# A change to a kernel

A Trainium2 kernel in raw Bass. Each change is traced through the code before it is run; then its result is given, and at the end why.

## The inputs

From the reference program:

~~~python
D_MODEL = 1024
BATCH = 1
SEQ = 1024
DEPTH = 1
CHUNK = 64
GDN_HEADS = 4
GDN_DK = 128
GDN_DV = 128
GDN_QK = GDN_HEADS * GDN_DK
GDN_VW = GDN_HEADS * GDN_DV
CONV_K = 4
FX_HEADS = 8
FX_DH = 64
FX_W = FX_HEADS * FX_DH
Q_BLOCK = 128
PEER_HEADS = 8
PEER_NKEYS = 128
PEER_DKEY = 256
PEER_TOPK = 16
PEER_NEXPERTS = PEER_NKEYS * PEER_NKEYS
PEER_TOKEN_BLOCK = 128
DEEPNORM_ALPHA = (2.0 * DEPTH) ** 0.25
DEEPNORM_BETA = (8.0 * DEPTH) ** -0.25
IN_SIZES = (GDN_QK, GDN_QK, GDN_VW, GDN_VW, GDN_HEADS, GDN_HEADS, FX_W, FX_W, FX_W, FX_HEADS, D_MODEL, D_MODEL)
IN_WIDTH = sum(IN_SIZES)
IN_VALUE_SEGMENTS = (2, 8)
kernel_name = 'hybrid_gdn_fox_peer_deepnorm'
_drawn_inputs = setup_inputs
def setup_inputs(seed: int = 0) -> dict:
    key = jax.random.key(seed)
    ks = jax.random.split(key, 20)
    f32 = jnp.float32
    L = DEPTH
    beta = DEEPNORM_BETA
    col_scale = np.ones((IN_WIDTH,), np.float32)
    off = np.cumsum((0,) + IN_SIZES)
    for seg in IN_VALUE_SEGMENTS:
        col_scale[off[seg]:off[seg + 1]] = beta
    nrm = jax.random.normal
    x = nrm(ks[0], (BATCH, SEQ, D_MODEL), f32)
    w_in = nrm(ks[1], (L, D_MODEL, IN_WIDTH), f32) * (D_MODEL ** -0.5) * jnp.asarray(col_scale)
    gdn_conv_w = nrm(ks[2], (L, CONV_K, 2 * GDN_QK + GDN_VW), f32) * (CONV_K ** -0.5)
    gdn_a_log = jnp.log(jax.random.uniform(ks[3], (L, GDN_HEADS), f32, 1.0, 16.0))
    dt = jnp.exp(jax.random.uniform(ks[4], (L, GDN_HEADS), f32, math.log(1e-3), math.log(1e-1)))
    gdn_dt_bias = dt + jnp.log(-jnp.expm1(-dt))
    gdn_norm_w = 1.0 + 0.02 * nrm(ks[5], (L, GDN_DV), f32)
    fox_f_bias = 2.0 + 0.1 * nrm(ks[6], (L, FX_HEADS), f32)
    w_out_gdn = nrm(ks[7], (L, GDN_VW, D_MODEL), f32) * (GDN_VW ** -0.5) * beta
    w_out_fox = nrm(ks[8], (L, FX_W, D_MODEL), f32) * (FX_W ** -0.5) * beta
    w_o = nrm(ks[9], (L, D_MODEL, D_MODEL), f32) * (D_MODEL ** -0.5) * beta
    ln1_g = 1.0 + 0.02 * nrm(ks[10], (L, D_MODEL), f32)
    ln1_b = 0.02 * nrm(ks[11], (L, D_MODEL), f32)
    peer_wq = nrm(ks[12], (L, D_MODEL, PEER_HEADS * PEER_DKEY), f32) * (D_MODEL ** -0.5)
    peer_keys = nrm(ks[13], (L, PEER_HEADS, 2, PEER_NKEYS, PEER_DKEY // 2), f32) * ((PEER_DKEY // 2) ** -0.5)
    peer_u = nrm(ks[14], (L, PEER_NEXPERTS, D_MODEL), f32) * (D_MODEL ** -0.5)
    peer_v = nrm(ks[15], (L, PEER_NEXPERTS, D_MODEL), f32) * beta
    ln2_g = 1.0 + 0.02 * nrm(ks[16], (L, D_MODEL), f32)
    ln2_b = 0.02 * nrm(ks[17], (L, D_MODEL), f32)
    return {'x': x, 'w_in': w_in, 'gdn_conv_w': gdn_conv_w, 'gdn_a_log': gdn_a_log, 'gdn_dt_bias': gdn_dt_bias, 'gdn_norm_w': gdn_norm_w, 'fox_f_bias': fox_f_bias, 'w_out_gdn': w_out_gdn, 'w_out_fox': w_out_fox, 'w_o': w_o, 'ln1_g': ln1_g, 'ln1_b': ln1_b, 'peer_wq': peer_wq, 'peer_keys': peer_keys, 'peer_u': peer_u, 'peer_v': peer_v, 'ln2_g': ln2_g, 'ln2_b': ln2_b}
def setup_inputs(seed=0):
    import zlib
    import numpy as np
    out = dict(_drawn_inputs(seed))
    spreads = {}
    factors = {'gdn_norm_w': 4.391, 'fox_f_bias': 35.928, 'ln2_g': 8.16, 'ln2_b': 8.214}
    for name, (base, spread) in spreads.items():
        noise = np.random.default_rng([zlib.crc32(name.encode()), seed]).standard_normal(out[name].shape)
        drawn = base * np.exp(spread * noise) if base else spread * noise
        out[name] = __import__('jax').numpy.asarray(drawn.astype(out[name].dtype))
    for name, factor in factors.items():
        out[name] = (out[name] * factor).astype(out[name].dtype)
    return out
~~~

## The kernel

This version passes the check below. Parts that the changes do not touch are left out, as marked.

~~~python
import concourse.bass as bass
from concourse import mybir
from contextlib import ExitStack
F32 = mybir.dt.float32
U32 = mybir.dt.uint32
ALU = mybir.AluOpType
ACT = mybir.ActivationFunctionType
AX = mybir.AxisListType
D = 1024
SEQ = 1024
P = 128
KB = D // P
T = 256
NB = SEQ // T
TT = T // P
NT = SEQ // P
GH = 4
FH = 8
FD = 64
PH = 8
TOPK = 16
SEL = PH * TOPK
ALPHA = 2.0 ** 0.25
NEG = -3.0e38
ROWS = 96
BETA0, FOX0 = 32, 64
LEVELS = 6
MA = (FH // 2) * 2 * TT
# ... lines 29 to 34 stand in the diff
         [("prod", c)] + [v for l in range(LEVELS) for v in [("lev", LEVELS * c + l)] + ([("og", c - 1)] if c and l == 1 else [])]
         + [("wu", c), ("ws", c), ("o", c)]] + [("og", TT - 1)]
ATTEND = [("att", m) for m in range(MA + 1)] + [("ot", 0)]
MERGE = [("mix", i) for i in range(8)] + [("wo", i) for i in range(2 * TT)] + [("ln", tt) for tt in range(TT)]
CHOOSE = [u for i in range(PH) for u in (("top", 2 * i), ("top", 2 * i + 1), ("cand", i), ("sel", i))] + [("idx", 0)]
def order():
    early = [("sm", 0)] + [("conv", c) for c in range(13)] + [("rT", 0)]
    beside = [u for u in PROJECT if u not in early] + [u for m in range(MA + 1) for u in (("att", m), ("ato", m))]
    gates = [("lev", LEVELS * (TT - 1) + l) for l in range(1, LEVELS)] + [(kind, TT - 1) for kind in ("ws", "o", "og")]
    units = [(kind, 0, i) for kind, i in early]
    done = 0
    for n, (kind, i) in enumerate(DELTA):
        units.append((kind, 0, i))
        upto = (n + 1) * len(beside) // len(DELTA)
        here, done = beside[done:upto], upto
        if (kind, i) in gates:
            m = 2 * gates.index((kind, i))
            half = (len(here) + 1) // 2
            here = here[:half] + [("gt", m)] + here[half:] + [("gt", m + 1)]
        units += [(k, 0, j) for k, j in here]
    units += [(kind, 0, i) for kind, i in ATTEND[-1:] + MERGE]
    for b in range(NB):
        if b:
            units += [(kind, b, i) for kind, i in DELTA + ATTEND + MERGE]
        after = PROJECT if b + 1 < NB else []
        done = 0
        for n, (kind, i) in enumerate(CHOOSE):
            units.append((kind, b, i))
            upto = min(len(after), max(0, (n - 1) * len(after) // (len(CHOOSE) - 4)))
            units += [(k, b + 1, j) for k, j in after[done:upto]]
            done = max(done, upto)
        assert done == len(after)
    return units
UNITS = order()
SHARE = {"sm": 8.0, "conv": 3.5, "z": 5.0, "rT": 1.5, "fqk": 3.5, "fv": 5.0, "prod": 18.0, "lev": 5.0, "wu": 4.0,
         "ws": 3.0, "o": 4.0, "og": 8.0, "att": 4.0, "ot": 4.0, "mix": 9.0, "wo": 6.0, "ln": 9.0,
         "top": 3.5, "cand": 6.5, "sel": 6.5, "idx": 3.0}
def share(kind, b):
    return SHARE[kind] * (1.0 + 0.7 * b if kind == "att" else 1.0)
def pace():
    first = UNITS.index(("idx", 0, 0))
    last = UNITS.index(("idx", NB - 1, 0))
    alone = UNITS.index(("top", NB - 1, 0))
    total = sum(share(kind, b) for kind, b, i in UNITS[first + 1:alone])
    dots, toks = [0], [0]
    ready, run, lately = 0, 0.0, 0
    for n, (kind, b, i) in enumerate(UNITS):
        if kind == "sel":
            ready, lately = T * b + TOPK * i, 0
        if kind == "idx" and b:
            ready = T * (b + 1)
        if n == first + 1:
            ready, base = T, dots[-1]
        lately += 1
        if n <= first:
            want = max(0, ready - TOPK) + round(TOPK * lately / 7) if ready else 0
# ... lines 91 to 147 left out
def item_loads():
    count, value = {}, {}
    for b in range(NB):
        merge = [("mix", i) for i in range(8)] if b else [("gt", i) for i in range(8)] + [("mo", i) for i in range(8)]
        for name, n in PITEMS + merge + [("wo", 0), ("wo", 1)] + [("pq", n) for n in range(16)]:
            half, q, _ = home(name, n)
# ... lines 154 to 157 left out
def build(nc, x, xT, w_qkv, w_z, w_sm, w_fqk, w_fv, w_mix, w_out, w_pq, conv_w, bias96, alog96,
          norm_w, ln, eu, ev, out):
    ctx = ExitStack()
    with ctx:
# ... lines 162 to 185 left out
        alog_c = sb("alog_c", [ROWS, 1])
        fcarry = sb("fcarry", [P, 1])
        eps_l2 = sb("eps_l2", [P, 1])
        normB = sb("normB", [P, P])
        ln2B = sb("ln2B", [P, 2, D])
        iota16 = sb("iota16", [P, TOPK])
        wslot = sb("wslot", [P, 2, 4096])
        eidx = sb("eidx", [P, 2 * TT, PH, TOPK], U32)
        idxT = sb("idxT", [P, 2 * TT, P], U32)
        gate = sb("gate", [P, 2 * TT, PH, TOPK])
        ring = sb("ring", [P, NR, D])
        h_cur = sb("h_cur", [P, 3, D])
        dots = sb("dots", [P, 2, SEL])
        wgt = sb("wgt", [P, SEL])
        wide32 = sb("wide32", [P, 32 * P])
        pst, pmv = sb("pst", [P, 2, 6]), sb("pmv", [P, 2])
        arena = sb("arena", [P, ARENA])
        class Region:
            def __init__(self, at):
                self.at = at
            def take(self, *shape, rows=P):
                n = 1
                for s in shape:
                    n *= s
                v = arena[0:rows, self.at:self.at + n]
                self.at += n
                assert self.at <= ARENA, self.at
                if len(shape) == 2:
                    v = v.rearrange("p (a b) -> p a b", a=shape[0])
                if len(shape) == 3:
                    v = v.rearrange("p (a b c) -> p a b c", a=shape[0], b=shape[1])
                return v
        r = Region(0)
        oTg = r.take(GH, T)
        rowsT = r.take(TT, ROWS)
        fqS = r.take(4, T)
        after_fq = r.at
        qkvS = r.take(12, T)
        zs = r.take(TT, 512)
        after_z = r.at
        xTs_ = r.take(KB, T)
        after_x = r.at
        sm = [r.take(T, rows=ROWS) for _ in range(6)]
        onesr = r.take(T, rows=ROWS)
        r = Region(after_x)
        fkst_ = r.take(2, T)
        acc, diag = Region(r.at).take(2, T), r.take(4, P)
        fvs_ = [r.take(512), Region(r.at).take(512)]
        raw = r.take(2, T + 3)
        rows = r.take(T, rows=ROWS)
        after_rows = r.at
        h1T = r.take(KB, T)
# ... lines 238 to 246 stand in the diff
        assert r.at <= ARENA - 2 * GH * P
        r = Region(after_z)
        nr = Region(r.at).take(8, T)
        kd, kbT, vn, qg, egB, DT, DTs, vb = (r.take(GH, P) for _ in range(8))
        sq = Region(r.at).take(8, T)
        MT, QK = r.take(GH, P), r.take(GH, P)
        X, Tm = r.take(GH, P), r.take(GH, P)
        Pm = r.take(GH, P)
        MS = r.take(2, GH, P)
        kbg, u, wT = kbT, Tm, Pm
        o = r.take(GH, P)
        colS = r.take(ROWS)
        gd, egc, be, ss, rs4 = (r.take(GH) for _ in range(5))
        r = Region(max(r.at, ARENA - 2 * GH * P))
        gB, bB = r.take(GH, P), r.take(GH, P)
        r = Region(after_fq)
        Osb_ = r.take(TT, 512)
        kh_ = r.take(2, SEQ)
        vh_ = r.take(2, SEQ // P, P)
        cB_ = r.take(2, SEQ)
        sx_ = r.take(2, SEQ)
        pT_ = r.take(SEQ // P, P)
        cBd_ = r.take(TT, P)
        oTf_ = r.take(4, T)
        nm, rsum, rinv = (sb(n, [P, 2]) for n in ("nm", "rsum", "rinv"))
        xTm_ = Region(ARENA - KB * T).take(KB, T)
        xTs0, Osb0, oTf0 = (ring[:, 2 * k:2 * k + n, :] for k, n in ((0, 2), (1, 1), (2, 1)))
        xTs0 = xTs0.rearrange("p a (k t) -> p (a k) t", t=T)
        Osb0 = Osb0.rearrange("p a (k t) -> p (a k) t", t=512)
        oTf0 = oTf0.rearrange("p a (k t) -> p (a k) t", t=T)
        fkst0, kh0 = ring[:, 5, 0:512], ring[:, 5, 512:1024]
        fvs0_, cB0 = ring[:, 6, :], ring[:, 7, 0:512]
        vh0, sx0 = ring[:, 7, 512:1024], ring[:, 8, 0:512]
        pT0, cBd0 = ring[:, 8, 512:768], ring[:, 8, 768:1024]
        fkst0, kh0, cB0, sx0 = (v.rearrange("p (a b) -> p a b", a=2) for v in (fkst0, kh0, cB0, sx0))
        pT0, cBd0 = (v.rearrange("p (a b) -> p a b", a=2) for v in (pT0, cBd0))
        vh0 = vh0.rearrange("p (a b c) -> p a b c", a=2, b=TT)
        sg0 = ring[:, 9:13, :].rearrange("p a (i k t) -> p (a i) k t", i=2, k=2)
        GB = [(B[2], B[5])] * 5 + [(B[0], B[1])] * 3
        xTs, xTm = [xTs0] + [xTs_] * (NB - 1), [xTs0] + [xTm_] * (NB - 1)
        fkst = [fkst0] + [fkst_] * (NB - 1)
        fvs = [[fvs0_[:, 0:512], fvs0_[:, 512:1024]]] + [fvs_] * (NB - 1)
        Osb, kh, vh, cB = ([a] + [v] * (NB - 1) for a, v in ((Osb0, Osb_), (kh0, kh_), (vh0, vh_), (cB0, cB_)))
        sx, pT, cBd, oTf = ([a] + [v] * (NB - 1) for a, v in ((sx0, sx_), (pT0, pT_), (cBd0, cBd_), (oTf0, oTf_)))
        PN, PF = [BY] + [B[4:6]] * (NB - 1), [BY] + [B[2:4]] * (NB - 1)
        SB = [[BY[0:1], BY[0:1]]] + [[B[0:2], B[2:4]]] * (NB - 1)
        TB = [BY[1:2]] + [B[4:6]] * (NB - 1)
        assert r.at <= ARENA - KB * T
        r = Region(after_fq)
        mixT = r.take(KB, T)
        h1 = r.take(TT, D)
        assert r.at <= after_z
        ln1B = Region(after_x).take(2, D)
        r = Region(after_rows)
# ... lines 301 to 304 left out
        s_w = [sems(f"s_w{i}_", 4) for i in range(2)]
# ... lines 306 to 323 left out
        s_gx, s_gxe, s_sel, s_iT, s_ixT = (sem(n) for n in ("s_gx", "s_gxe", "s_sel", "s_iT", "s_ixT"))
# ... lines 325 to 328 left out
        def flat(v):
            return v.rearrange("p a b -> p (a b)")
# ... lines 331 to 338 left out
        def _(sp):
            for dst, src in ((cw[:, :, :], conv_w), (bias_c[:, :], bias96), (alog_c[:, :], alog96),
                             (normB[:, :], norm_w.to_broadcast([P, P]))):
                sp.dma_start(dst, src).then_inc(s_cst, 16)
            for k in range(2):
                sp.dma_start(ln2B[:, k, :], ln[2 + k:3 + k, :].to_broadcast([P, D])).then_inc(s_cst, 16)
# ... lines 345 to 349 left out
            def fetch(name, n):
                half, q, size = home(name, n)
                src = source(name, n)
                dst = weights(name, n) if name != "sm" else weights(name, n)[:, 0:KB * ROWS]
                sp.dma_start(dst.rearrange("p (k c) -> p k c", k=src.shape[1]), src).then_inc(s_w[half][q], 16)
# ... lines 355 to 378 left out
            def gates(tile):
                for dst, r0 in ((gB, 0), (bB, BETA0)):
                    for h in range(GH):
                        sp.dma_start(dst[:, h, :], d_rows[r0 + h:r0 + h + 1, tile * P:(tile + 1) * P]
                                     .to_broadcast([P, P])).then_inc(s_gb, 16)
# ... lines 384 to 412 left out
            def forget(b, i, j):
                W, row = T * (b + 1), FOX0 + 2 * i + j
                sp.dma_start(cB[b][:, j, 0:W], d_rows[row:row + 1, 0:W].to_broadcast([P, W])).then_inc(s_cb[j], 16)
# ... lines 416 to 439 left out
            def ot(b, i):
# ... lines 441 to 443 left out
                for k in range(2):
                    sp.dma_start(ln1B[:, k, :], ln[k:k + 1, :].to_broadcast([P, D])).then_inc(s_xn, 16)
# ... lines 446 to 486 left out
            work = {"sm": sm_, "conv": conv, "z": z, "fqk": fqk, "rT": rT, "prod": prod, "wu": wu, "att": att, "gt": gt,
                    "ot": ot, "mix": mix, "wo": wo, "ln": ln_, "top": top, "cand": cand_}
# ... lines 489 to 494 left out
        def _(pool):
# ... lines 496 to 502 left out
            pool.iota(iota16[:, :], [[1, TOPK]], base=0, channel_multiplier=0, allow_small_or_imprecise_dtypes=True)
# ... lines 504 to 532 left out
            def gather_u(k):
                n, c = divmod(k, SEL)
                if c % TOPK == 0:
                    pool.wait_ge(s_sel, PH * (n // TT) + c // TOPK + 1)
                place_free(UPOS[k])
                pool.indirect_dma_start(
                    out=ring[:, UPOS[k] % NR, :], out_offset=None, in_=eu,
                    in_offset=bass.IndirectOffsetOnAxis(
                        ap=eidx[:, n % (2 * TT), c // TOPK, c % TOPK:c % TOPK + 1], axis=0),
# ... lines 542 to 560 left out
        def _(act):
            act.wait_ge(s_const, 1)
            act.wait_ge(s_cst, 16 * 6)
            act.activation(alog_c[:, :], alog_c[:, :], ACT.Exp).then_inc(s_cst2, 1)
# ... lines 565 to 584 left out
            def sm_(b, i):
                act.wait_ge(s_smE, b + 1)
                act.activation(sm[2], sm[1], ACT.Exp, scale=-1.0)
                act.activation(sm[5], sm[0], ACT.Exp, scale=-1.0).then_inc(s_smX, 1)
# ... lines 589 to 651 left out
            def prod(b, c):
                n = TT * b + c
                if c == 0:
                    for k in range(4):
                        act.wait_ge(g["ssum"], 4 * b + k + 1)
                        act.activation(flat(nr[:, 2 * k:2 * k + 2, :]), B[k][:, :], ACT.Ln, bias=eps_l2[:, :])
                    act.drain()
                    act.activation(nr, nr, ACT.Exp, scale=-0.5).then_inc(g["norm"], 1)
# ... lines 660 to 663 left out
                act.activation(egB, gB, ACT.Exp)
                act.activation(DT, DT, ACT.Exp)
                act.activation(gd, gd, ACT.Exp)
                act.activation(egc, colS[:, 0:GH], ACT.Exp).then_inc(g["exps"], 1)
            def lev(b, cl):
                c, l = divmod(cl, LEVELS)
                n = TT * b + c
                if l == 0:
# ... lines 672 to 680 left out
                    act.activation(flat(Tm), B[1][:, :], ACT.Copy).then_inc(g["t0"], 1)
                act.wait_ge(g["lp"], n * LEVELS + l + 1)
                act.activation(flat(Pm), B[4][:, :], ACT.Copy).then_inc(g["lpe"], 1)
            def wu(b, c):
                act.wait_ge(g["wu"], TT * b + c + 1)
                act.activation(flat(wT), B[1][:, :], ACT.Copy).then_inc(g["wte"], 1)
            def o_(b, c):
                act.wait_ge(g["o"], TT * b + c + 1)
                act.activation(flat(o), B[4][:, :], ACT.Copy)
# ... lines 690 to 695 left out
                act.activation(rs4, ss, ACT.Exp, scale=-0.5).then_inc(g["rt"], 1)
# ... lines 697 to 701 left out
            def att(b, m):
                if m < MA:
                    r, w = m % 2, (TT * b + m % TT + 1) * P
                    act.wait_ge(s_sc[r], (MA // 2) * b + m // 2 + 1)
                    act.activation(sx[b][:, r, 0:w], sx[b][:, r, 0:w], ACT.Exp, bias=nm[:, r:r + 1],
                                   accum_out=rsum[:, r:r + 1]).then_inc(s_ex[r], 1)
                if m:
                    nk = TT * b + (m - 1) % TT + 1
                    act.wait_ge(s_T, MA * b + m)
                    act.wait_ge(s_O, MA * b + m - 1)
                    for k0 in range(0, nk, 4):
                        k1 = min(nk, k0 + 4)
                        last = act.activation(flat(pT[b][:, k0:k1, :]), TB[b][k0 // 4][:, 0:(k1 - k0) * P], ACT.Copy)
                    last.then_inc(s_Te, 1)
            def ot(b, i):
                for tt in range(TT):
                    act.wait_ge(s_OT, TT * b + tt + 1)
                    act.activation(oTf[b][:, :, tt * P:(tt + 1) * P],
                                   B[4 + tt % 2][:, :].rearrange("p (a b) -> p a b", a=4), ACT.Copy).then_inc(s_OTe, 1)
            def gt(b, m):
                i, k = divmod(m, 2)
                act.wait_ge((s_ga, s_gb2)[k][i % 2], i // 2 + 1)
                act.activation(sg0[:, i, k, :], GB[i][k][:, 0:T], ACT.Exp, scale=-1.0).then_inc((s_sga, s_sg)[k][i % 2], 1)
            def mix(b, i):
                if b == 0:
                    return
                j, done = i % 2, 4 * b + i // 2
                act.wait_ge(s_ga[j], done + 1)
                act.wait_ge(s_mix[j], done)
                act.activation(sg[:, j, 0, :], B[3 * j][:, 0:T], ACT.Sigmoid).then_inc(s_sga[j], 1)
                act.wait_ge(s_gb2[j], done + 1)
                act.activation(sg[:, j, 1, :], B[3 * j + 2][:, 0:T], ACT.Sigmoid).then_inc(s_sg[j], 1)
            def ln_(b, tt):
                act.wait_ge(s_var, TT * b + tt + 1)
                act.activation(mv[:, 1:2], mv[:, 1:2], ACT.Sqrt).then_inc(s_std, 1)
                act.wait_ge(s_hT, TT * b + tt + 1)
                for k in range(2):
                    last = act.activation(h1T[:, 4 * k:4 * k + 4, tt * P:(tt + 1) * P],
                                          B[2 * (tt % 2) + k][:, :].rearrange("p (a b) -> p a b", a=4), ACT.Copy)
                last.then_inc(s_hTe, 1)
            def queries(it):
                act.wait_ge(s_pq, it + 1)
                act.wait_ge(s_scr, it)
                act.activation(flat(qp), B[0][:, :], ACT.Copy).then_inc(s_pqe, 1)
            def scores(it):
                act.wait_ge(s_scr, it + 1)
                act.wait_ge(s_top, it)
                act.activation(sc.rearrange("p a b c -> p (a b c)"), B[1][:, :], ACT.Copy).then_inc(s_sce, 1)
            def top(b, n):
                i, j = divmod(n, 2)
                if n == 0:
                    queries(PH * b)
                    scores(PH * b)
                elif j == 0:
                    exps(PH * b + i - 1)
                elif i + 1 < PH:
# ... lines 758 to 764 stand in the diff
            def idx(b, i):
                exps(PH * (b + 1) - 1)
                act.wait_ge(s_iT, b + 1)
                if b >= 2:
                    act.wait_ge(s_vq, (P // 4) * TT * (b - 1))
                act.activation(idxT[:, TT * b % (2 * TT):TT * b % (2 * TT) + TT, :],
                               B[0][:, 0:TT * P].rearrange("p (a b) -> p a b", a=TT), ACT.Copy).then_inc(s_ixT, 1)
            work = {"sm": sm_, "conv": conv, "z": z, "rT": rT, "fqk": fqk, "fv": fv, "prod": prod, "lev": lev, "wu": wu,
                    "o": o_, "og": og_, "att": att, "ot": ot, "gt": gt, "mix": mix, "ln": ln_, "top": top, "cand": cand_,
                    "idx": idx}
            for s, (kind, b, i) in enumerate(UNITS):
                if kind in work:
                    work[kind](b, i)
                experts(s + 1)
            for s in range(len(UNITS) + 1, len(DOTS)):
                experts(s)
        @block.vector
        def _(dve):
            dve.wait_ge(s_const, 1)
            dve.wait_ge(s_cst, 16 * 6)
            dve.wait_ge(s_cst2, 1)
            dve.tensor_scalar(alog_c[:, :], alog_c[:, :], -1.0, None, ALU.mult)
            dve.drain()
            def top16(vals, v16, i16):
                dve.max(v16[:, 0:8], vals)
                dve.drain()
                dve.max_index(i16[:, 0:8].bitcast(U32), v16[:, 0:8], vals)
                dve.drain()
                dve.match_replace(vals, v16[:, 0:8], vals, NEG)
# ... lines 794 to 800 stand in the diff
                dve.drain()
                dve.bn_aggr(mean_var[:, 0:2], flat(stats[:, :, :]))
                dve.drain()
                return dve.tensor_scalar(mean_var[:, 1:2], mean_var[:, 1:2], 1e-5, None, ALU.add)
            def normed(v, gb, mean_var):
                dve.reciprocal(mean_var[:, 1:2], mean_var[:, 1:2])
                dve.drain()
                dve.tensor_scalar(v, v, mean_var[:, 0:1], mean_var[:, 1:2], ALU.subtract, ALU.mult)
                dve.drain()
                dve.tensor_tensor(v, v, gb[:, 0, :], ALU.mult)
                dve.drain()
                return dve.tensor_tensor(v, v, gb[:, 1, :], ALU.add)
            def experts(s):
                for n in range(NT):
                    y = h_cur[:, n % 3, :]
                    if s == SUMMED[n] + 2:
                        dve.wait_ge(s_ys, n + 1)
                        normed(y, ln2B, pmv).then_inc(s_y, 1)
                    if s == SUMMED[n] + 1:
                        dve.wait_ge(s_vq, (P // 4) * (n + 1))
                        for k in range(2):
                            last = dve.scalar_tensor_tensor(y[:, k * 512:(k + 1) * 512], y[:, k * 512:(k + 1) * 512],
                                                            ALPHA, BY[k][:, :], ALU.mult, ALU.add)
                        last.then_inc(s_yev, 1)
                        dve.drain()
                        moments(y, pst, pmv).then_inc(s_yv, 1)
                    if s == DOTTED[n] + 1:
                        dve.wait_ge(s_gel, n + 1)
                        dve.tensor_tensor(wgt[:, :], wgt[:, :], gate[:, n % (2 * TT), :, :].rearrange("p h k -> p (h k)"),
                                          ALU.mult).then_inc(s_wm, 1)
                for k in range(DOTS[s - 1], DOTS[s]):
                    n, c = divmod(k, SEL)
                    if c == 0:
                        dve.wait_ge(s_h[n % 3], 16 * (n // 3 + 1))
                        dve.wait_ge(s_gel, max(0, n - 1))
                    p = UPOS[k]
                    dve.wait_ge(s_row[p % NR], 16 * (p // NR + 1))
                    row = ring[:, p % NR, :]
                    dve.tensor_tensor_reduce(
                        out=row, in0=row, in1=h_cur[:, n % 3, :], scale=1.0, scalar=0.0,
                        op0=ALU.mult, op1=ALU.add, accum_out=dots[:, n % 2, c:c + 1]).then_inc(s_dot, 1)
            def sm_(b, i):
                dve.wait_ge(s_proj, projected(b, "sm", 0))
                dve.wait_ge(s_rowst, 16 * b)
                V, A, E, U, L, XS = sm
                dve.tensor_scalar(V, B[4][0:ROWS, 0:T], bias_c[:, :], None, ALU.add)
                dve.memset(onesr, 1.0)
                dve.drain()
                dve.scalar_tensor_tensor(A, V, -1.0, V, ALU.mult, ALU.max).then_inc(s_smE, 1)
                dve.wait_ge(s_smX, b + 1)
                dve.tensor_scalar(U, E, 1.0, None, ALU.add).then_inc(s_smU, 1)
                dve.drain()
                dve.tensor_scalar(A, U, -1.0, None, ALU.add)
                dve.drain()
                dve.tensor_scalar(rows, A, 0.0, None, ALU.is_equal)
                dve.drain()
                dve.tensor_scalar(A, A, 1e-30, None, ALU.max)
                dve.tensor_tensor(rows, rows, E, ALU.mult)
# ... lines 859 to 861 left out
                dve.tensor_tensor(A, A, E, ALU.mult)
                dve.drain()
                dve.wait_ge(s_smL, b + 1)
                dve.tensor_tensor(L, L, A, ALU.mult)
                dve.drain()
                dve.tensor_tensor(L, L, rows, ALU.add)
                dve.tensor_scalar(A, V, 0.0, None, ALU.max)
                dve.tensor_scalar(U, V, 0.0, None, ALU.min)
                dve.tensor_scalar(XS, XS, 1.0, None, ALU.add)
                dve.drain()
                dve.tensor_tensor(A, A, L, ALU.add)
                dve.tensor_tensor(U, U, L, ALU.subtract)
                dve.reciprocal(rows, XS)
                dve.drain()
                dve.tensor_scalar(A, A, alog_c[:, :], None, ALU.mult)
                dve.drain()
                for tt in range(TT):
                    s = slice(tt * P, (tt + 1) * P)
                    dve.tensor_tensor_scan(rows[0:GH, s], onesr[0:GH, s], A[0:GH, s], 0.0, ALU.mult, ALU.add)
                dve.tensor_tensor_scan(rows[FOX0:FOX0 + FH, :], onesr[FOX0:FOX0 + FH, :], U[FOX0:FOX0 + FH, :],
                                       fcarry[FOX0:FOX0 + FH, :], ALU.mult, ALU.add).then_inc(s_rows, 1)
                dve.drain()
                dve.tensor_copy(fcarry[FOX0:FOX0 + FH, :], rows[FOX0:FOX0 + FH, T - 1:T])
            def conv(b, c):
# ... lines 886 to 893 left out
                dve.tensor_scalar(aj, rj[:, 0:T], cw[:, c, 0:1], None, ALU.mult)
                for k in range(1, 4):
                    dve.drain()
                    last = dve.scalar_tensor_tensor(aj, rj[:, k:k + T], cw[:, c, k:k + 1], aj, ALU.mult, ALU.add)
# ... lines 898 to 900 left out
            def prod(b, c):
# ... lines 902 to 910 left out
                if c == 0:
                    dve.tensor_tensor(sq, qkvS[:, 0:8, :], qkvS[:, 0:8, :], ALU.mult).then_inc(g["sq"], 1)
# ... lines 913 to 915 left out
                for h in range(GH):
                    dve.tensor_scalar(DT[:, h, :], gB[:, h, :], colS[:, h:h + 1], 0.0, ALU.subtract, ALU.min)
                dve.tensor_tensor(gd, gB[:, :, P - 1], colS[:, 0:GH], ALU.subtract).then_inc(g["diff"], 1)
                if c == 0:
                    dve.wait_ge(g["norm"], b + 1)
                    dve.tensor_tensor(qkvS[:, 4:8, :], qkvS[:, 4:8, :], nr[:, 4:8, :], ALU.mult)
                    dve.scalar_tensor_tensor(qkvS[:, 0:4, :], qkvS[:, 0:4, :], P ** -0.5, nr[:, 0:4, :], ALU.mult, ALU.mult)
                    dve.drain()
                dve.tensor_tensor(kbT, qkvS[:, 4:8, part], bB, ALU.mult).then_inc(g["qk"], 1)
                dve.wait_ge(g["exps"], n + 1)
                dve.tensor_tensor(DT, DT, incl[:, None, :].to_broadcast([P, GH, P]), ALU.mult)
                dve.tensor_tensor(qg, qkvS[:, 0:4, part], egB, ALU.mult)
                dve.tensor_tensor(be, egc, colS[:, BETA0:BETA0 + GH], ALU.mult)
# ... lines 929 to 931 left out
                dve.tensor_tensor(DTs, DT, strict[:, None, :].to_broadcast([P, GH, P]), ALU.mult)
            def lev(b, cl):
# ... lines 934 to 936 left out
                if l == 0:
                    dve.wait_ge(g["prod"], n + 1)
                    dve.tensor_tensor(flat(MT), B[4][:, :], flat(DTs), ALU.mult)
                    dve.drain()
                    dve.tensor_tensor(X, MT, levmask[:, 0:1, :].to_broadcast([P, GH, P]), ALU.mult)
                    dve.drain()
                    dve.tensor_tensor(X, ident[:, None, :].to_broadcast([P, GH, P]), X, ALU.subtract).then_inc(g["x0"], 1)
                    for k in range(2):
                        dve.tensor_tensor(MS[:, k, :, :], MT, levmask[:, k + 1:k + 2, :].to_broadcast([P, GH, P]),
                                          ALU.mult).then_inc(g["ms"], 1)
                    dve.tensor_tensor(flat(QK), B[5][:, :], flat(DT), ALU.mult)
                    dve.wait_ge(g["scaled"], n + 1)
                    for h in range(GH):
                        last = dve.tensor_scalar(kbg[:, h, :], B[2][:, h * P:(h + 1) * P], be[:, h:h + 1], None, ALU.mult)
# ... lines 951 to 953 left out
                if l < LEVELS - 1:
                    dve.wait_ge(g["tp"], n * (LEVELS - 1) + l + 1)
                    dve.tensor_tensor(flat(Tm), flat(Tm), B[1][:, :], ALU.subtract).then_inc(g["tx"], 1)
                dve.wait_ge(g["lt"], n * LEVELS + l + 1)
                dve.tensor_tensor(flat(X), flat(X), B[0][:, :], ALU.subtract).then_inc(g["lx"], 1)
                if l + 2 < LEVELS:
                    dve.tensor_tensor(MS[:, l % 2, :, :], MT, levmask[:, l + 3:l + 4, :].to_broadcast([P, GH, P]),
                                      ALU.mult).then_inc(g["ms"], 1)
            def wu(b, c):
                dve.drain()
                dve.wait_ge(g["wu"], TT * b + c + 1)
                dve.tensor_copy(flat(u), B[2][:, :])
            def ws(b, c):
                dve.drain()
                dve.wait_ge(g["ws"], TT * b + c + 1)
                dve.tensor_tensor(flat(vn), flat(u), B[3][:, :], ALU.subtract).then_inc(g["vn"], 1)
            def o_(b, c):
                dve.wait_ge(g["o"], TT * b + c + 1)
                for h in range(GH):
                    last = dve.scalar_tensor_tensor(state[:, h, :], state[:, h, :], egB[:, h, P - 1:P],
                                                    B[5][:, h * P:(h + 1) * P], ALU.mult, ALU.add)
                last.then_inc(g["S"], 1)
            def og_(b, c):
# ... lines 977 to 979 left out
                for h in range(GH):
                    dve.scalar_tensor_tensor(o[:, h, :], o[:, h, :], rs4[:, h:h + 1], normB[:, :], ALU.mult, ALU.mult)
                dve.drain()
                dve.wait_ge(s_natev[c], 4 * b + 1)
                dve.tensor_tensor(flat(o), flat(o), zs[:, c, :], ALU.mult).then_inc(g["og"], 1)
            def att(b, m):
                if m == 0 and b:
                    dve.wait_ge(g["oT"], TT * (b + 1))
                if m < MA:
# ... lines 989 to 991 left out
                    if qt == 0:
                        dve.wait_ge(s_cb[j], 16 * (4 * b + i + 1))
                        dve.tensor_tensor(cBd[b], cB[b][:, j, b * T:(b + 1) * T].rearrange("p (a b) -> p a b", a=TT),
                                          negup[:, None, :].to_broadcast([P, TT, P]), ALU.add)
# ... lines 996 to 999 left out
                    for k0 in range(0, n_full, 512):
                        k1 = min(n_full, k0 + 512)
                        dve.tensor_tensor(sx[b][:, r, k0:k1], SB[b][r][k0 // 512][:, 0:k1 - k0], cB[b][:, j, k0:k1],
                                          ALU.subtract)
                    off = n_full % 512
                    dve.tensor_tensor(sx[b][:, r, n_full:n_full + P], SB[b][r][n_full // 512][:, off:off + P],
                                      cBd[b][:, qt, :], ALU.subtract)
                    dve.drain()
                    dve.tensor_reduce(nm[:, r:r + 1], sx[b][:, r, 0:nk * P], AX.X, ALU.max, negate=True).then_inc(s_sc[r], 1)
                if b:
                    ato(b, m)
            def ato(b, m):
                if m:
                    i, mm, r = (m - 1) // 4, (m - 1) % 4, (m - 1) % 2
                    j, qt = divmod(mm, TT)
                    dve.wait_ge(s_O, MA * b + m)
                    dve.reciprocal(rinv[:, r:r + 1], rsum[:, r:r + 1])
                    dve.drain()
                    dve.tensor_scalar(Osb[b][:, qt, i * P + FD * j:i * P + FD * (j + 1)], TB[b][0][:, 0:FD],
                                      rinv[:, r:r + 1], None, ALU.mult).then_inc(s_Oe, 1)
            def gated0(i):
                dve.wait_ge(s_sga[i % 2], i // 2 + 1)
                dve.wait_ge(s_sg[i % 2], i // 2 + 1)
                dve.tensor_scalar(sg0[:, i, :, :], sg0[:, i, :, :], 1.0, None, ALU.add)
                dve.drain()
                dve.reciprocal(sg0[:, i, :, :], sg0[:, i, :, :])
            def gt(b, m):
                i, k = divmod(m, 2)
                if k and i:
                    gated0(i - 1)
            def mix(b, i):
                j, done = i % 2, 4 * b + i // 2
                if b == 0 and i == 0:
                    gated0(7)
                gates = sg[:, j, :, :] if b else sg0[:, i, :, :]
                dve.drain()
                dve.wait_ge(s_sg[j], done + 1)
                dve.wait_ge(s_yb[j], done + 1)
                for k in range(2):
                    dve.tensor_tensor(mt[:, k, :], gates[:, k, :], B[3 * j + 1 - k][:, 0:T], ALU.mult)
                dve.drain()
                dve.tensor_tensor(mixT[:, i, :], mt[:, 0, :], mt[:, 1, :], ALU.add).then_inc(s_mix[j], 1)
            def wo(b, i):
                nh, tt = divmod(i, TT)
                if i == 0:
                    dve.wait_ge(s_xn, 48 * (b + 1))
                part = h1[:, tt, nh * 512:(nh + 1) * 512]
                dve.wait_ge(s_nat, 2 * TT * b + i + 1)
                dve.scalar_tensor_tensor(part, part, ALPHA, B[4 + tt][:, :], ALU.mult, ALU.add).then_inc(s_natev[tt], 1)
            def ln_(b, tt):
                dve.drain()
                moments(h1[:, tt, :], st, mv).then_inc(s_var, 1)
                dve.wait_ge(s_std, TT * b + tt + 1)
                normed(h1[:, tt, :], ln1B, mv).then_inc(s_h1, 1)
            def top(b, n):
                i, j = divmod(n, 2)
                if j == 0:
# ... lines 1057 to 1113 stand in the diff
            work = {"sm": sm_, "conv": conv, "prod": prod, "lev": lev, "wu": wu, "ws": ws, "o": o_, "og": og_, "att": att, "ato": ato,
                    "gt": gt, "mix": mix, "wo": wo, "ln": ln_, "top": top, "cand": cand_, "sel": sel, "idx": idx}
            for s, (kind, b, i) in enumerate(UNITS):
                if kind in work:
                    work[kind](b, i)
                experts(s + 1)
            for s in range(len(UNITS) + 1, len(DOTS)):
                experts(s)
        @block.tensor
        def _(pe):
            pe.wait_ge(s_const, 1)
            def experts(s):
                for n in range(NT):
                    if s == BEGUN[n]:
                        pe.wait_ge(s_wm, n + 1)
                        pe.wait_ge(s_yev, n)
                        pe.transpose(BY[0][:, 0:P], wgt[:, :], ident[:, :]).then_inc(s_wT, 1)
                        pe.wait_ge(s_w32, n + 1)
                for q in range(TOKS[s - 1] // 4, TOKS[s] // 4):
                    m = q % 32
                    for j in range(4):
                        p = VPOS[4 * q + j]
                        pe.wait_ge(s_row[p % NR], 16 * (p // NR + 1))
                    for k in range(2):
                        for j in range(4):
                            at = (32 * j + m) * 32
                            last = pe.matmul(BY[k][32 * j:32 * j + 32, :], wide32[:, at:at + 32],
                                             ring[:, VPOS[4 * q + j] % NR, k * 512:(k + 1) * 512],
                                             start=(m == 0), stop=(m == 31))
                    last.then_inc(s_vq, 1)
            def arrived(b, name, n):
                half, q, size = home(name, n)
                pe.wait_ge(s_w[half][q], 16 * LOADS[b, name, n])
            def block_mm(bank, w, rhs, nk=KB, k0=0):
                for k in range(nk):
                    last = pe.matmul(bank, w[:, k0 + k, :], rhs[:, k, :], start=(k == 0), stop=(k == nk - 1))
                return last
            def transpose4(bank, src):
                for h in range(4):
                    last = pe.transpose(bank[:, h * P:(h + 1) * P], src[:, h, :], ident[:, :])
                return last
            def heads(bank, lhs, rhs):
                for h in range(GH):
                    last = pe.matmul(bank[:, h * P:(h + 1) * P], lhs[:, h, :], rhs[:, h, :], start=True, stop=True)
                return last
            def item(name, n, k):
                return weights(name, n).rearrange("p (k c) -> p k c", k=k)
            def sm_(b, i):
                pe.wait_ge(s_xT, 16 * (b + 1))
                arrived(b, "sm", 0)
                for k in range(2):
                    pe.wait_ge(s_natev[k], 4 * b)
# ... lines 1166 to 1222 left out
            def prod(b, c):
# ... lines 1224 to 1235 left out
                if c == 0:
                    pe.wait_ge(g["sq"], b + 1)
                    pe.wait_ge(g["oT"], n)
                    for k in range(4):
                        pe.matmul(B[k][:, :], ones[:, :], flat(sq[:, 2 * k:2 * k + 2, :]), start=True, stop=True
# ... lines 1241 to 1250 left out
            def lev(b, cl):
                c, l = divmod(cl, LEVELS)
                n = TT * b + c
                if l == 0:
                    pe.wait_ge(g["x0"], n + 1)
                    transpose4(B[1], X).then_inc(g["t0p"], 1)
# ... lines 1257 to 1265 left out
                if l < LEVELS - 1:
                    heads(B[1], X, Pm).then_inc(g["tp"], 1)
                heads(B[0], Pm, X).then_inc(g["lt"], 1)
            def wu(b, c):
# ... lines 1270 to 1275 left out
                heads(B[1], kbg, X)
                heads(B[2], X, vb).then_inc(g["wu"], 1)
# ... lines 1278 to 1401 left out
            def scores(b, i):
                pe.wait_ge(s_pqe, PH * b + i + 1)
                pe.wait_ge(s_sce, PH * b + i)
                for j in range(2):
                    w = item("pq", 2 * i + j, 9)
                    for tt in range(TT):
                        at = (j * TT + tt) * P
                        last = pe.matmul(B[1][:, at:at + P], qp[:, j, tt * P:(tt + 1) * P], w[:, 8, :],
# ... lines 1410 to 1426 left out
            work = {"sm": sm_, "conv": conv, "z": z, "rT": rT, "fqk": fqk, "fv": fv, "prod": prod, "lev": lev, "wu": wu,
                    "ws": ws, "o": o_, "og": og_, "att": att, "ato": ato, "ot": ot, "gt": gt, "mix": mix, "wo": wo, "ln": ln_, "top": top,
                    "cand": cand_, "idx": idx}
# ... lines 1430 to 1482 left out
~~~

## The check

Each version is built for the chip and then run in the instruction-level simulator with its race detector on. The run must end, and the outputs must be finite and agree with the reference within bounds. A version can fail by a data race, a semaphore race, a deadlock, NaN or inf, wrong values, a read of memory that it has not written, or a refusal by the build. The simulator fills memory that was never written with NaN and refuses most reads of bytes that still belong to an earlier tile.

## Change 1, to the kernel above

~~~diff
--- before.py
+++ after.py
@@ -29,6 +29,7 @@
 ARENA = 16070
 NR = 15
 LAG = 8
+NCAND = 2 * TOPK // 2 + (TOPK - 1) * TOPK // 2
 PROJECT = ([("sm", 0)] + [("conv", c) for c in range(13)] + [("z", 0), ("z", 1), ("rT", 0)]
            + [("fqk", c) for c in range(8)] + [("fv", 0), ("fv", 1)])
 DELTA = [u for c in range(TT) for u in
@@ -238,9 +239,10 @@
         qp = r.take(2, T)
         sc = r.take(2, TT, P)
         tv, ti, tf = (r.take(2, TT, TOPK) for _ in range(3))
-        cand = Region(r.at).take(TT, 256)
-        eq = r.take(TT * TOPK, TOPK)
-        bv, bi, ba, bb, fa, fb = (r.take(TT, TOPK) for _ in range(6))
+        cand = r.take(TT, NCAND)
+        eq = Region(0).take(2 * TT * TOPK, TOPK)
+        bv, bi, bw = (r.take(TT, TOPK) for _ in range(3))
+        pos, fab = (r.take(2, TT, TOPK) for _ in range(2))
         eidf = r.take(TT, SEL)
         gsum = r.take(TT)
         st, mv = r.take(2, 6), r.take(2)
@@ -758,7 +760,7 @@
                     queries(PH * b + i + 1)
             def exps(it):
                 act.wait_ge(s_gx, it + 1)
-                act.activation(bv, bv, ACT.Exp).then_inc(s_gxe, 1)
+                act.activation(bw, bw, ACT.Exp).then_inc(s_gxe, 1)
             def cand_(b, i):
                 if i + 1 < PH:
                     scores(PH * b + i + 1)
@@ -794,7 +796,7 @@
                 dve.drain()
                 dve.max(v16[:, 8:16], vals)
                 dve.drain()
-                dve.max_index(i16[:, 8:16].bitcast(U32), v16[:, 8:16], vals)
+                return dve.max_index(i16[:, 8:16].bitcast(U32), v16[:, 8:16], vals)
             def moments(v, stats, mean_var):
                 for k in range(2):
                     dve.bn_stats(stats[:, k, :], v[:, k * 512:(k + 1) * 512])
@@ -1057,57 +1059,57 @@
                     dve.wait_ge(s_sce, PH * b + i + 1)
                 dve.drain()
                 for tt in range(TT):
-                    top16(sc[:, j, tt, :], tv[:, j, tt, :], ti[:, j, tt, :])
-                dve.drain()
-                last = dve.tensor_copy(tf[:, j, :, :], ti[:, j, :, :].bitcast(U32))
+                    last = top16(sc[:, j, tt, :], tv[:, j, tt, :], ti[:, j, tt, :])
                 if j == 1:
                     last.then_inc(s_top, 1)
             def gated(b, i):
                 e0 = TT * b % (2 * TT)
                 dve.wait_ge(s_gxe, PH * b + i + 1)
-                dve.tensor_reduce(gsum, bv, AX.X, ALU.add)
+                dve.tensor_reduce(gsum, bw, AX.X, ALU.add)
                 dve.drain()
                 dve.reciprocal(gsum, gsum)
                 dve.drain()
-                dve.tensor_tensor(gate[:, e0:e0 + TT, i, :], bv,
+                dve.tensor_tensor(gate[:, e0:e0 + TT, i, :], bw,
                                   gsum[:, :, None].to_broadcast([P, TT, TOPK]), ALU.mult)
                 dve.drain()
             def cand_(b, i):
                 dve.drain()
                 if i:
                     gated(b, i - 1)
+                tail = TOPK // 2
+                dve.tensor_copy(tf, ti.bitcast(U32))
                 for tt in range(TT):
-                    dve.tensor_tensor(cand[:, tt, :].rearrange("p (a b) -> p a b", a=TOPK),
-                                      tv[:, 0, tt, :, None].to_broadcast([P, TOPK, TOPK]),
-                                      tv[:, 1, tt, None, :].to_broadcast([P, TOPK, TOPK]), ALU.add)
+                    dve.tensor_scalar(cand[:, tt, 0:TOPK], tv[:, 1, tt, :], tv[:, 0, tt, 0:1], None, ALU.add)
+                    dve.tensor_tensor(cand[:, tt, TOPK:].rearrange("p (a b) -> p a b", b=tail),
+                                      tv[:, 0, tt, 1:, None].to_broadcast([P, TOPK - 1, tail]),
+                                      tv[:, 1, tt, None, 0:tail].to_broadcast([P, TOPK - 1, tail]), ALU.add)
                 dve.drain()
                 for tt in range(TT):
                     top16(cand[:, tt, :], bv[:, tt, :], bi[:, tt, :])
                 dve.drain()
-                dve.tensor_scalar(ba.bitcast(U32), bi.bitcast(U32), 4, None, ALU.logical_shift_right)
-                dve.tensor_scalar(bb.bitcast(U32), bi.bitcast(U32), 15, None, ALU.bitwise_and)
-                for tt in range(TT):
-                    dve.tensor_scalar(gsum[:, tt:tt + 1], bv[:, tt, 0:1], 1.0, None, ALU.mult)
-                dve.drain()
-                for tt in range(TT):
-                    last = dve.tensor_scalar(bv[:, tt, :], bv[:, tt, :], gsum[:, tt:tt + 1], None, ALU.subtract)
-                last.then_inc(s_gx, 1)
+                dve.tensor_tensor(bw, bv, bv[:, :, 0:1].to_broadcast([P, TT, TOPK]), ALU.subtract).then_inc(s_gx, 1)
+                dve.tensor_scalar(pos[:, 0, :, :].bitcast(U32), bi.bitcast(U32), 3, None, ALU.logical_shift_right)
+                dve.tensor_scalar(pos[:, 1, :, :].bitcast(U32), bi.bitcast(U32), 7, None, ALU.bitwise_and)
             def sel(b, i):
                 e0 = TT * b % (2 * TT)
-                for src, f, k in ((ba, fa, 0), (bb, fb, 1)):
-                    dve.tensor_copy(f, src.bitcast(U32))
-                    dve.drain()
-                    dve.tensor_tensor(eq, flat(f)[:, :, None].to_broadcast([P, TT * TOPK, TOPK]),
-                                      iota16[:, None, :].to_broadcast([P, TT * TOPK, TOPK]), ALU.is_equal)
-                    dve.drain()
-                    for tt in range(TT):
-                        e = eq[:, tt * TOPK:(tt + 1) * TOPK, :]
-                        dve.tensor_tensor(e, e, tf[:, k, tt, None, :].to_broadcast([P, TOPK, TOPK]), ALU.mult)
-                    dve.drain()
-                    dve.tensor_reduce(flat(f), eq, AX.X, ALU.add)
-                    dve.drain()
+                fa, fb, far = fab[:, 0, :, :], fab[:, 1, :, :], pos[:, 0, :, :]
+                dve.drain()
+                dve.tensor_copy(fab, pos.bitcast(U32))
+                dve.drain()
+                dve.tensor_scalar(far, fa, 1.0, float(TOPK // 2), ALU.is_equal, ALU.mult)
+                dve.tensor_scalar(fa, fa, -1.0, 0.0, ALU.add, ALU.max)
+                dve.drain()
+                dve.tensor_tensor(fb, fb, far, ALU.add)
+                dve.drain()
+                dve.tensor_tensor(eq, fab.rearrange("p k t i -> p (k t i)")[:, :, None].to_broadcast([P, 2 * TT * TOPK, TOPK]),
+                                  iota16[:, None, :].to_broadcast([P, 2 * TT * TOPK, TOPK]), ALU.is_equal)
+                dve.drain()
+                hot = eq.rearrange("p (l a) i -> p l a i", a=TOPK)
+                dve.tensor_tensor(hot, hot, tf.rearrange("p k t i -> p (k t) i")[:, :, None, :].to_broadcast([P, 2 * TT, TOPK, TOPK]), ALU.mult)
+                dve.drain()
+                dve.tensor_reduce(fab.rearrange("p k t i -> p (k t i)"), eq, AX.X, ALU.add)
+                dve.drain()
                 dve.scalar_tensor_tensor(eidf[:, :, i * TOPK:(i + 1) * TOPK], fa, float(P), fb, ALU.mult, ALU.add)
-                dve.drain()
                 dve.scalar_tensor_tensor(eidx[:, e0:e0 + TT, i, :], fa, float(P), fb, ALU.mult, ALU.add).then_inc(s_sel, 1)
             def idx(b, i):
                 gated(b, PH - 1)
~~~

### Trace

**Step 1. The hunks in order.**
- Hunk 1 adds NCAND = 2·16//2 + 15·16//2 = 16 + 120 = 136.
- Hunk 2 makes cand [TT, 136] with its own space, moves eq to arena column 0 with 64×16 elements, replaces ba, bb, fa, fb by pos and fab, and adds bw. eidf, gsum, st and mv shift.
- Hunk 3: the ACT exponential works on bw, still between s_gx and s_gxe.
- Hunk 4: top16 returns its last `max_index`.
- Hunk 5: s_top moves onto that `max_index`. The tf copy moves to cand_, gated uses bw, and the candidate build, the index decode and the one-hot lookup are rewritten. Some drains go.

**Step 2. Is the pruned candidate set complete?** tv holds 16 descending values per side. A pair (a, b) is matched or beaten by (a+1)(b+1)−1 others. The dropped pairs have a≥1 and b≥8, so at least 2·9−1 = 17 others are at least as large. None is needed. Columns 0..15 hold a=0, b=0..15. Columns 16..135 hold a=1..15, b=0..7. The slice `cand[:, tt, TOPK:]` has 120 columns, viewed as 15×8. Both inputs broadcast to [P,15,8], so the shapes agree.

**Step 3. Does the decode invert that layout?** pos0 = p>>3 and pos1 = p&7.
- p=5 gives 0, 5: far=0, fa=max(−1,0)=0, fb=5. Right.
- p=11 gives 1, 3: far=8, fa=0, fb=11. Right.
- p=16 gives 2, 0: fa=1, fb=0. Right.
- p=135 gives 16, 7: fa=15, fb=7. Right.

All of these are small integers, exact in fp32.

**Step 4. Decode hazards on VectorE.** `dve.tensor_copy(fab, pos.bitcast(U32))` has a drain before and after it, so overwriting pos[:,0] as far comes after the read. The far instruction reads fa, and the next one overwrites fa with no drain between. That is write-after-read. The Trainium skill's VectorE page warns only of a later read missing an earlier write. The reader goes first in a strict FIFO. The read-after-write of far by the fb add has a drain, as does each later stage. The last two instructions only read fa and fb and write eidf and eidx, so the drain removed between them protected no dependence.

**Step 5. The lookup.** fab flattens as (k t i), 2·2·16 = 64 rows. eq is [P,64,16]. The view `"p (l a) i -> p l a i"` with a=16 has l = k·2+t. tf viewed as "(k t) i" has the same l, broadcast over a. Row (k,t,i) therefore multiplies its one-hot by tf[k,t,:], and the sum picks the selected index. k=0 pairs with fa and side 0, k=1 with fb and side 1. The instruction has three free dimensions beside the partitions. The skill's DVE operand page gives tensor_tensor three 3-D patterns. The SBUF page counts partitions separately, in num_active_channels, so three free dimensions appear to fit. All starts are at partition 0, so no quadrant mismatch arises.

**Step 6. Who else owns columns 0..1023?** `oTg = r.take(GH, T)` is 4·256 = 1024 columns at 0, and eq is 64·16 = 1024. The overlap is exact and rowsT at 1024 is untouched. By name, oTg carries the gated delta output into the merge. CHOOSE of b follows MERGE of b in UNITS, and only PROJECT of b+1 is interleaved. Its printed targets start at 1024 or later. DELTA of b+1 comes after the last CHOOSE unit.

Could PE still be reading oTg at the first eq write? DVE's mix does `dve.wait_ge(s_yb[j], done + 1)` and reads both product banks for all i=0..7, before wo, ln and sel. Could ACT or another writer refill oTg for b+1 before eq is finished? The refill depends on o being gated by DVE, `.then_inc(g["og"], 1)`, which sits after sel on DVE's queue. The PE and ACT bodies between are left out; the printed chain orders both directions.

**Step 7. Arena positions.** after_rows: 8384+512+512+512+518+256 = 10694. h1T ends at 12742, qp 13254, sc 13766, and tv/ti/tf 13958. cand adds 272 → 14230, bv/bi/bw 96 → 14326, pos/fab 128 → 14454, eidf 256 → 14710, gsum 2, st 12, mv 2 → 14726. The limit is 16070−1024 = 15046, so the assert holds. gB and bB begin at 15046, clear of all of it.

**Step 8. New overlap of eidf.** The delta scratch runs from 6336: the eight tiles end at 10432, MT/QK 11456, X/Tm 12480, Pm 12992, MS 14016, o 14528, colS 14624, small columns 14644. eidf formerly started at 14662. It now covers 14454..14710, over the end of o, colS and gd. If idx has PE transpose eidf, can DELTA b+1 overwrite it early? ACT's idx waits `s_iT`, and ACT writes o only after g["o"] from PE. The writer of colS is in left-out lines. gd depends on colS, and PE's prod comes after its idx. Nothing printed lets a writer go ahead of PE. xTm_ (14022 onward) already covered the old eidf and cand, and it overlaps delta scratch, so its load must already come later than this phase.

**Step 9. s_top and tf.** ACT's scores waits s_top before rewriting sc. The last reader of sc is the final `max_index` of tt=1, which now carries the increment, and tt=0's reads precede it behind drains. The tf copy moved to cand_, after its opening `dve.drain()`, so ti is settled. It covers both k. Its first reader is sel, behind many drains, and the next top comes after sel, so ti and tf are not overwritten early.

**Step 10. bw.** cand_(i) runs gated(i−1), which waits s_gxe and ends with a drain, before writing bw. At i=0 the previous block's idx has run gated(7). bv is drained after top16, then bw = bv − bv[0], incrementing s_gx. ACT touches only bw, so DVE may refill bv freely. gate takes the exponentials over their sum, as before. gsum has only gated as a user now.

**Step 11. eidf behind s_sel.** If a consumer of eidf waits on s_sel, eidx is the later instruction on the same FIFO, so its completion covers eidf. PE's idx body is left out.

**Step 12. Weighing.** No fault was found. The riskiest new access is the eq write over oTg, closed by DVE's s_yb waits before it and g["og"] after it. Remaining doubt lies in the three-free-dimension operands, the undrained far/fa pair and the unseen colS writer. The forecast is a pass.

Verdict before the run: it passes the check (chance of passing: 87 in 100).

### Result

The version passed the check. It also gave the right result on a Trainium2 chip.

## Why change 1 passed

A near version failed with a data race:

~~~text
RaceCondition: Single-core race (core 0)
READ(arena) without proper synchronization with prior op WRITE(arena) which is DVE instruction #370, but this READ is only synchronized with DVE instructions through #368.
Prior Instruction I-11794 : DVE TensorScalarPtr out=[dt.uint32@arena_set+14326:[[16070, 128], [1, 32]]] in=[dt.uint32@arena_set+14262:[[16070, 128], [1, 32]], 3] op0=AluOpType.logical_shift_right reverse0=False op1=AluOpType.bypass reverse1=False apply_transpose=False is_tensor_scalar_addr=False is_scalar_tensor_tensor=False is_tensor_tensor_scan=False negate_second_output=False 
[cut]
~~~

From that version to this one:

~~~diff
--- before.py
+++ after.py
@@ -1094,4 +1094,5 @@
                 e0 = TT * b % (2 * TT)
                 fa, fb, far = fab[:, 0, :, :], fab[:, 1, :, :], pos[:, 0, :, :]
+                dve.drain()
                 dve.tensor_copy(fab, pos.bitcast(U32))
                 dve.drain()
~~~

The place most easily broken is the handover of `pos` from `cand_` to `sel`. `cand_` ends with two shift/mask writes, `logical_shift_right` into `pos[:, 0, :, :]` and `bitwise_and` into `pos[:, 1, :, :]`, with no drain after them. `sel` then reads both in `dve.tensor_copy(fab, pos.bitcast(U32))`. The opening `dve.drain()` of `sel` is the line that keeps this right.

The near version lacks only that line. Its message names DVE instruction #370, a `logical_shift_right` writing at 14326 from 14262. Adding up the arena gives `bi` at 14262 and `pos` at 14326, so this is the first decode write. The read was synchronized only through #368. The message is cut before the reader, which is likely the `tensor_copy` into `fab`.

The deciding rule comes from the message, and the Trainium skill's VectorE page agrees: the automatic pipeline flush does not make a same-engine read-after-write safe. In the earlier kernel `ba` and `bb` were written before a `dve.drain()` inside `cand_`, which protected the copies in `sel`. The change moved the decode behind the `s_gx` increment, past the last drain there, so the new drain took over.

The trace in hindsight. The forecast was right. Step 4 decided it: it noted that the copy "has a drain before and after it", yet never said that the first drain guards the undrained `pos` writes of `cand_`, and step 12 ranked the `eq` overlap as riskiest instead.

No step's conclusion is found false, but step 8 is loose in two places. `eidf` at 14454 to 14710 also lies over `egc`, `be`, `ss` and `rs4`, which end at 14644, and `xTm_` from 14022 covered the old `cand` (13958 to 14470) only in part. The rest of the recount agrees: 136 candidates, `pos` at 14326, `eidf` at 14454 to 14710, the end at 14726 against 15046.

The result settles, for this version, the three-free-dimension operands and the undrained `far`/`fa` pair, in the simulator and on the chip. Steps 6, 8 and 11 rested on left-out bodies. Step 8 also inferred the order of the `xTm_` load from the passing layout.

To carry over. When a change moves VectorE writes past the last drain of one work unit and another unit reads them, look for a drain between the last write and the first read across the unit boundary.
